# A change to a kernel

A Trainium2 kernel in raw Bass. Each change is traced through the code before it is run; then its result is given, and at the end why.

## The inputs

From the reference program:

~~~python
D_MODEL = 1024
BATCH = 1
SEQ = 512
DEPTH = 1
DEC_BATCH = 8
DEC_SEQ = 8
PAST_LEN = 4096
PAGE_SIZE = 128
GLA_HEADS = 4
GLA_DK = (D_MODEL // 2) // GLA_HEADS
GLA_DV = D_MODEL // GLA_HEADS
GLA_GATE_RANK = 16
GLA_TAU = 16.0
HGRN_EXPAND = 128
HGRN_HEADS = D_MODEL // HGRN_EXPAND
HGRN_DV = D_MODEL // HGRN_HEADS
LB_FLOOR = 1e-20
D_FF = ((8 * D_MODEL // 3 + 255) // 256) * 256
CHUNK = 64
EPS = 1e-6
SPLIT_SIZES = (
    GLA_HEADS * GLA_DK,
    GLA_HEADS * GLA_DK,
    GLA_HEADS * GLA_DV,
    GLA_HEADS * GLA_DV,
    GLA_GATE_RANK,
    HGRN_HEADS * HGRN_EXPAND,
    HGRN_HEADS * HGRN_EXPAND,
    HGRN_HEADS * HGRN_DV,
    HGRN_HEADS * HGRN_DV,
    D_MODEL,
    D_MODEL,
)
D_IN = sum(SPLIT_SIZES)
kernel_name = "gla_hgrn2_parallel_decoder_step"
_drawn_inputs = setup_inputs
def setup_inputs(seed: int = 0) -> dict:
    key = jax.random.key(seed)
    ks = jax.random.split(key, 16)
    f32 = jnp.float32
    nrm = lambda k, s, sc: jax.random.normal(k, s, f32) * sc
    gain = lambda k, s: 1.0 + 0.05 * jax.random.normal(k, s, f32)
    return {
        "x_prompt": nrm(ks[0], (BATCH, SEQ, D_MODEL), 1.0),
        "x_sample": nrm(ks[1], (DEC_BATCH, DEC_SEQ, D_MODEL), 1.0),
        "state_gla": nrm(ks[2], (DEPTH, DEC_BATCH, GLA_HEADS, GLA_DK, GLA_DV), 0.5),
        "state_hgrn": nrm(ks[3], (DEPTH, DEC_BATCH, HGRN_HEADS, HGRN_EXPAND, HGRN_DV), 0.5),
        "norm_mix_pre": gain(ks[4], (DEPTH, D_MODEL)),
        "norm_mix_post": gain(ks[5], (DEPTH, D_MODEL)),
        "norm_ffn_pre": gain(ks[6], (DEPTH, D_MODEL)),
        "norm_ffn_post": gain(ks[7], (DEPTH, D_MODEL)),
        "w_in": nrm(ks[8], (DEPTH, D_MODEL, D_IN), D_MODEL ** -0.5),
        "gla_w_lr2": nrm(ks[9], (DEPTH, GLA_GATE_RANK, GLA_HEADS * GLA_DK), GLA_GATE_RANK ** -0.5),
        "gla_b_lr": nrm(ks[10], (DEPTH, GLA_HEADS * GLA_DK), 0.1),
        "gla_onorm": gain(ks[11], (DEPTH, GLA_DV)),
        "hgrn_lb": nrm(ks[12], (DEPTH, HGRN_HEADS * HGRN_EXPAND), 0.5),
        "hgrn_onorm": gain(ks[13], (DEPTH, HGRN_DV)),
        "w_out": nrm(ks[14], (DEPTH, D_MODEL, D_MODEL), D_MODEL ** -0.5),
        "w_ffn_in": nrm(jax.random.fold_in(ks[15], 0), (DEPTH, D_MODEL, 2 * D_FF), D_MODEL ** -0.5),
        "w_ffn_out": nrm(jax.random.fold_in(ks[15], 1), (DEPTH, D_FF, D_MODEL), D_FF ** -0.5),
    }
def setup_inputs(seed=0):
    import zlib
    import numpy as np
    out = dict(_drawn_inputs(seed))
    spreads = {}
    factors = {}
    for name, (base, spread) in spreads.items():
        noise = np.random.default_rng([zlib.crc32(name.encode()), seed]).standard_normal(out[name].shape)
        drawn = base * np.exp(spread * noise) if base else spread * noise
        out[name] = __import__('jax').numpy.asarray(drawn.astype(out[name].dtype))
    for name, factor in factors.items():
        out[name] = (out[name] * factor).astype(out[name].dtype)
    return out
~~~

## The kernel

This version passes the check below. Parts that the changes do not touch are left out, as marked.

~~~python
from contextlib import ExitStack
import concourse.bass as bass
import concourse.mybir as mybir
ALU = mybir.AluOpType
ACT = mybir.ActivationFunctionType
F32 = mybir.dt.float32
F32R = mybir.dt.float32r
I32 = mybir.dt.int32
P = 128
D = 1024
KT = D // P
TP, NB, SL = 512, 8, 8
TS = NB * SL
T = TP + TS
HT = T // 2
C = 128
NC = TP // C
NT = NC + 1
# ... lines 19 to 27 left out
G = GH
ENDS = [0]
for _w in (512, 512, 1024, 1024, GR, 1024, 1024, 1024, 1024, 1024, 1024):
    ENDS.append(ENDS[-1] + _w)
GQ, GK, GV, GG, GLR, HQ, HF, HI, HG, GA, GB = ENDS[:-1]
UNITS = [(HF, 256, 0), (HF, 256, 1), (GK, 128, 0), (GQ, 128, 0), (HQ, 256, 0), (HQ, 256, 1),
         *[("v", q, q) for q in range(4)],
         (GA, 256, 0), (GG, 256, 0), (GA, 256, 1), (GG, 256, 1),
         (GB, 256, 0), (HG, 256, 0), (GB, 256, 1), (HG, 256, 1)]
NU = len(UNITS)
# ... lines 38 to 43 stand in the diff
KPAIRS = FT // 2
ND = 2 * KPAIRS
ORDER = (NC, 0, 1, 2, 3)
OUT_BANK = ((0, 1, 2, 3, 4), (5, 6, 7, 0, 1))
TURN_BANK = (2, 4, 6, 2, 4)
SET = ((6, 7, 2, 3), (0, 1, 4, 5))
F_BANK = {(0, 4): 6, (0, 0): 7, (0, 1): 2, (0, 2): 3, (0, 3): 0, (1, 4): 1, (1, 0): 4, (1, 1): 5, (1, 2): 6, (1, 3): 7}
# ... lines 51 to 56 left out
PRODUCT_NO = {im: r for r, im in enumerate(PAIR_ORDER)}
# ... lines 58 to 77 left out
NRAW, NSPL = 2, 3
# ... lines 79 to 101 left out
def build(nc, x_prompt, x_sample, state_gla, state_hgrn, norm_mix_pre, norm_mix_post, norm_ffn_pre,
# ... lines 103 to 107 left out
    def sem(name):
        return keep.enter_context(nc.semaphore(name))
    x_hi = sb("x_hi", [P, KT, T], F32R)
    x_lo = sb("x_lo", [P, KT, T], F32R)
    w_raw_t = sb("w_raw_t", [P, NRAW, KT, P])
    w_hi_t = sb("w_hi_t", [P, NSPL, KT, P], F32R)
    w_lo_t = sb("w_lo_t", [P, NSPL, KT, P], F32R)
    ident = sb("ident", [P, P])
    eps_c = sb("eps_c", [P, 1])
    one_c = sb("one_c", [P, 1])
    gain = sb("gain", [P, 2, KT])
    stat = sb("stat", [P, 2, NT])
    h_t = sb("h_t", [P, NT, D])
    ps = keep.enter_context(nc.psum_tensor("ps", [P, 8, 512], F32))
    def proj(u):
        return ps[:, 2 * (u % 2):2 * (u % 2) + 2, 0:HT]
    def out_bank(half, c):
        return ps[:, OUT_BANK[half][c], :]
    def slot(j, name):
        first = 4 + 2 * PLACE[j, name][0]
        return ps[:, first:first + 2, :].rearrange("p a b -> p (a b)")
# ... lines 129 to 132 left out
    w_lo = sem("w_lo")
    low_s = sem("low_s")
    unit_done = sem("unit_done")
    unit_free = sem("unit_free")
    step_done = sem("step_done")
    step_free = [sem("step_free0"), sem("step_free1")]
    small = sem("small")
    consts = sem("consts")
# ... lines 141 to 147 stand in the diff
    turned = sem("turned")
    x_hi_s = sem("x_hi_s")
    x_lo_s = sem("x_lo_s")
    lb_a = sem("lb_a")
    lb_d = sem("lb_d")
    st_in = sem("st_in")
    st_out = sem("st_out")
# ... lines 155 to 180 left out
    win_v, wout_v, wf1_v, wf2_v = v2(w_in), v2(w_out), v2(w_ffn_in), v2(w_ffn_out)
# ... lines 182 to 185 left out
    tok = lambda c: P if c < NC else TS
# ... lines 187 to 189 left out
    def load_unit(eng, u, src, nk=KT):
        eng.dma_start(w_raw_t[:, u % NRAW, 0:nk, :], src).then_inc(w_raw[u % NRAW], 16)
    def rows(t):
        return t.rearrange("p k n -> p (k n)").rearrange("p (a n) -> p a n", a=2)
    def load_out(eng, u):
        half, kp = divmod(u - UB, KT // 2)
        eng.dma_start(rows(w_raw_t[:, u % NRAW, :, :]),
                      wout_v[:, 2 * kp:2 * kp + 2, half * HALF:(half + 1) * HALF]).then_inc(w_raw[u % NRAW], 16)
    def load_values(eng, u, j, q):
        out = rows(w_raw_t[:, u % NRAW, :, :])
        for i, col in enumerate((GV, HI)):
            eng.dma_start(out[:, :, i * DVG:(i + 1) * DVG],
                          win_v[:, 2 * q:2 * q + 2, col + j * DVG:col + (j + 1) * DVG]).then_inc(w_raw[u % NRAW], 16)
# ... lines 203 to 206 left out
    def split_hi(u, nk=KT):
        nc.scalar.activation(w_hi_t[:, u % NSPL, 0:nk, :], w_raw_t[:, u % NRAW, 0:nk, :],
                             ACT.Copy).then_inc(w_hi, 1)
    def split_lo(u, nk=KT):
        nc.vector.tensor_tensor(w_lo_t[:, u % NSPL, 0:nk, :], w_raw_t[:, u % NRAW, 0:nk, :],
                                w_hi_t[:, u % NSPL, 0:nk, :].bitcast(F32), ALU.subtract).then_inc(w_lo, 1)
    def unit_passes(u, out, hi, lo, nk=KT, first=True, last=True, ready=None):
        todo = [(w, x, k) for k in range(nk) for w, x in ((w_lo_t, hi), (w_hi_t, lo), (w_hi_t, hi))]
        for i, (w, x, k) in enumerate(todo):
# ... lines 216 to 221 left out
    xh = lambda k, q: x_hi[:, k, q * HT:(q + 1) * HT]
    xl = lambda k, q: x_lo[:, k, q * HT:(q + 1) * HT]
    merged = sb("merged", [P, KT, T])
    sa = ExitStack()
    A = lambda name, shape, dt=F32: sb(name, shape, dt, sa)
    Am = A("Am", [P, NC * 3, C])
    As = A("As", [P, 3, TS])
    Q = A("Q", [P, 3, T])
    O = A("O", [P, 4, T])
# ... lines 231 to 248 left out
    ones = A("ones", [P, P])
# ... lines 250 to 255 left out
    x_both = A("x_both", [P, KT, P], F32R)
    k_flat = k_t[:, :, :].rearrange("p a b -> p (a b)")
    kblk = [t[:, :, :].rearrange("p a b -> p (a b)")[:, 0:NB * P].rearrange("p (b d) -> p b d", b=NB) for t in (T3, B)]
    over, at = {1: Z[:, :, :]}, 0
    for L in (2, 4, 8, 16, 32, 64, 128):
        blocks = (T if L <= SL else TP) // L
        over[L] = B[:, :, :].rearrange("p a b -> p (a b)")[:, at:at + 3 * blocks].rearrange("p (h n) -> p h n", h=3)
# ... lines 263 to 276 stand in the diff
    def sqo(j, d):
        return E2[:, d, :] if d < 2 else norm_rows(j)[d - 2]
    def rs(j, h):
        return norm_rows(j)[(2, 0, 1)[h]]
    def rs_two(j):
        return Q[:, 0:2, :] if j == G - 1 else k_flat[:, 0:2 * T].rearrange("p (a t) -> p a t", a=2)
    def in_parts(j):
# ... lines 284 to 290 left out
    def out_w(u, hi):
        if u - UB in (3, 4, 5, 7):
            return (xe_hi if hi else xe_lo)[:, {3: 0, 4: 1, 5: 2, 7: 0}[u - UB], 0:D].rearrange("p (a n) -> p a n", a=2)
        slot = (UB + 1 if u == UB + 6 else u) % NSPL
        return rows((w_hi_t if hi else w_lo_t)[:, slot, :, :])
    def out_hi(act, u):
        act.wait_ge(w_raw[u % NRAW], loaded(u))
        act.activation(out_w(u, True), rows(w_raw_t[:, u % NRAW, :, :]), ACT.Copy).then_inc(w_hi, 1)
    def out_lo(dve, u):
        dve.wait_ge(w_hi, u + 1)
        dve.tensor_tensor(out_w(u, False), rows(w_raw_t[:, u % NRAW, :, :]), out_w(u, True).bitcast(F32), ALU.subtract).then_inc(w_lo, 1)
    def out_part(pe, u, c, kk, first, last):
        half, kp = divmod(u - UB, KT // 2)
        k = 2 * kp + kk
        cols = slice(c * P, (c + 1) * P) if c < NC else slice(T - P, T)
        hi, lo = out_w(u, True), out_w(u, False)
        for i, (x, w) in enumerate(((x_hi, lo), (x_lo, hi), (x_hi, hi))):
# ... lines 308 to 313 left out
    def ss_rows(i, b):
        first = TS * (i % 2) + 32 * (b // 4)
        return slice(first, first + 32)
# ... lines 317 to 328 left out
    fa = work[:, 0:2 * T].rearrange("p (a n) -> p a n", a=2)
    fu = work[:, 2 * T:4 * T].rearrange("p (a n) -> p a n", a=2)
    fs = work[:, 4 * T:5 * T]
    part = sb("part", [P, 2, NT])
    blocks = ExitStack()
    block = blocks.enter_context(nc.Block())
    @block.sync
# ... lines 336 to 344 stand in the diff
            sp.dma_start(t, v).then_inc(small, 16)
        for j in range(G):
            for n, (col, width, t) in enumerate(UNITS):
                if j == 0 and n == 0:
                    continue
                u = j * NU + n + 1
                sp.wait_ge(w_lo, u)
                if col == "v":
                    load_values(sp, u, j, t)
                else:
                    first = j * width + col + t * P
                    load_unit(sp, u, win_v[:, :, first:first + P])
        for u in range(UB, UB + 5):
            sp.wait_ge(w_lo, u)
            load_out(sp, u)
    @block.gpsimd
    def _(pool):
        n = 0
        for t in (ident, ones, mask, rowm):
            ins = nc.gpsimd.memset(t[:], 0.0 if t is ident else 1.0)
            ins.then_inc(consts, 1)
            n += 1
        pool.wait_ge(consts, n)
        nc.gpsimd.affine_select(out=ident[:], in_=ident[:], compare_op=ALU.not_equal, fill=1.0, base=0,
                                pattern=[[-1, P]], channel_multiplier=1).then_inc(consts, 1)
        n += 1
        nc.gpsimd.tensor_copy(ones_r[:, :], ones[:, :]).then_inc(consts, 1)
        n += 1
        pool.wait_ge(w_raw[0], loaded(0))
        nc.gpsimd.tensor_copy(w_hi_t[:, 0, :, :], w_raw_t[:, 0, :, :]).then_inc(w_hi, 1)
        pool.wait_ge(w_hi, 1)
        nc.gpsimd.tensor_tensor(w_hi_t[:, 0, :, GR:2 * GR], w_raw_t[:, 0, :, 0:GR], w_hi_t[:, 0, :, 0:GR].bitcast(F32),
                                ALU.subtract).then_inc(low_s, 1)
        pool.wait_ge(low_s, 1)
        nc.gpsimd.tensor_copy(w_hi_t[:, 0, :, 2 * GR:4 * GR], w_hi_t[:, 0, :, 0:2 * GR].bitcast(F32)).then_inc(w_lo, 2)
        pool.wait_ge(w_raw[1], loaded(1))
        nc.gpsimd.tensor_copy(w_hi_t[:, 1, :, :], w_raw_t[:, 1, :, :]).then_inc(w_hi, 1)
        pool.wait_ge(w_hi, 2)
        nc.gpsimd.tensor_tensor(w_lo_t[:, 1, :, :], w_raw_t[:, 1, :, :], w_hi_t[:, 1, :, :].bitcast(F32), ALU.subtract).then_inc(w_lo, 1)
        pool.wait_ge(consts, n)
        for i, L in enumerate(LEVELS):
            m = mask[:, i, :].rearrange("p (a r) -> p a r", r=L)
            nc.gpsimd.affine_select(out=m, in_=m, compare_op=ALU.is_ge, fill=0.0, base=0,
                                    pattern=[[-2 * L, C // 2 // L], [0, L]], channel_multiplier=1).then_inc(consts, 1)
            n += 1
            pool.wait_ge(consts, n)
            nc.gpsimd.affine_select(out=m, in_=m, compare_op=ALU.is_ge, fill=0.0, base=L - 1,
                                    pattern=[[2 * L, C // 2 // L], [0, L]], channel_multiplier=-1).then_inc(consts, 1)
            n += 1
        nc.gpsimd.affine_select(out=rowm[:], in_=rowm[:], compare_op=ALU.is_ge, fill=0.0, base=0,
                                pattern=[[-SL, 2 * NB]], channel_multiplier=1).then_inc(consts, 1)
        n += 1
        pool.wait_ge(consts, n)
        nc.gpsimd.affine_select(out=rowm[:], in_=rowm[:], compare_op=ALU.is_ge, fill=0.0, base=SL - 1,
                                pattern=[[SL, 2 * NB]], channel_multiplier=-1).then_inc(consts, 1)
        n += 1
        pool.wait_ge(consts, n)
        nc.gpsimd.tensor_tensor(rowm[:, 0:NB], rowm[:, 0:NB], rowm[:, NB:2 * NB], ALU.add).then_inc(consts, 1)
        n += 1
        for t in (Am[:], As[:]):
            nc.gpsimd.memset(t, 0.0).then_inc(consts, 1)
            n += 1
        assert n == CONSTS, n
        pool.wait_ge(turned, NT)
# ... lines 409 to 412 left out
        def store_states(j):
# ... lines 414 to 421 left out
            if in_parts(j):
                pool.wait_ge(sq_hi, j + 1)
                for h in (1, 2):
                    nc.gpsimd.tensor_tensor(square_part(j, h, False), norm_rows(j)[h - 1], square_part(j, h, True).bitcast(F32),
                                            ALU.subtract).then_inc(sq_lo, 1)
# ... lines 427 to 429 left out
        def add_squares(j):
            pool.wait_ge(o_sq, j * 4 + 2)
            nc.gpsimd.tensor_tensor(E2[:, 0, :], E2[:, 0, :], E2[:, 1, :], ALU.add).then_inc(sq_sum, 1)
            if in_parts(j):
                pool.wait_ge(sq_sum, summed(j) - 2)
                nc.gpsimd.tensor_copy(square_part(j, 0, True), E2[:, 0, :]).then_inc(sq_sum, 1)
                pool.wait_ge(sq_sum, summed(j) - 1)
# ... lines 437 to 445 stand in the diff
            pool.wait_ge(st_out, j * 80 + 80)
            load_states(j + 1)
        store_states(G - 1)
    @block.scalar
# ... lines 450 to 468 stand in the diff
        split_hi(2)
        act.wait_ge(lb_d, 1)
        act.activation(lb[:, 1, :], lb[:, 1, :], ACT.Exp).then_inc(lb_a, 1)
        act.wait_ge(lb_d, 2)
        act.activation(lb[:, 5, :], lb[:, 5, :], ACT.Ln, scale=-1.0, bias=one_c[:, :]).then_inc(lb_a, 1)
        act.wait_ge(unit_done, 1)
        act.activation(halves(glr[:, :]), glr_out[0:4 * GR], ACT.Copy).then_inc(unit_free, 1)
# ... lines 476 to 480 left out
        def evacuate(j, n):
            src = proj(j * NU + n + 1)
            act.wait_ge(unit_done, j * NU + n + 2)
            if n < 2:
                act.activation(halves(Z[:, 1 + n, :]), src, ACT.Copy).then_inc(unit_free, 1)
            elif n == 2:
                act.activation(halves(K[:, 0, :]), src, ACT.Copy).then_inc(unit_free, 1)
            elif n < 6:
                act.activation(halves(Q[:, n - 3, :]), src, ACT.Copy,
                               scale=float(P) ** -0.5 if n == 3 else 1.0).then_inc(unit_free, 1)
            elif n % 2 == 0:
                act.wait_ge(gate_s, j * 4 + (n - GATE0) // 2 + 1)
                act.activation(halves(E2[:, 0, :]), src, ACT.Sigmoid).then_inc(unit_free, 1)
            else:
                act.activation(halves(E2[:, 1, :]), src, ACT.Sigmoid)
                act.activation(halves(Gt[:, (n - GATE0) // 2, :]), src, ACT.Copy).then_inc(unit_free, 1)
                act.drain().then_inc(gate_in, 1)
        def spread(h):
            for b in range(NB):
                ins = act.activation(kblk[h][:, b, :], k_t[:, NC, h * P:(h + 1) * P], ACT.Copy, scale=rowm[:, b:b + 1])
            ins.then_inc(kblk_s, 1)
        def values(j, i):
# ... lines 503 to 505 left out
            else:
                act.wait_ge(unit_done, j * NU + GATE0 + 1)
            if c < NC:
                ins = act.activation(v_t[:, c, :], ps[:, V_BANK[c], :], ACT.Copy)
# ... lines 510 to 513 left out
            else:
                act.activation(v_swap_t[0:TS, :], ps[TS:P, V_BANK[c], :], ACT.Copy)
                act.activation(v_swap_t[TS:P, :], ps[0:TS, V_BANK[c], :], ACT.Copy).then_inc(v_swap, 1)
        def output(j, d):
            freed(act.activation(O[:, d, :], step(j, f"o{d}")[:, 0:T], ACT.Copy), j, f"o{d}")
        def squares(j, d0):
            act.drain()
            for d in (d0, d0 + 1):
                act.activation(sqo(j, d), O[:, d, :], ACT.Square)
                act.drain().then_inc(o_sq, 1)
            if d0 == 2 and in_parts(j):
                for h in (1, 2):
                    ins = act.activation(square_part(j, h, True), norm_rows(j)[h - 1], ACT.Copy)
                ins.then_inc(sq_hi, 1)
        def norm(j, heads):
            for h in heads:
                s = step(j, f"norm{h}")
                freed(act.activation(halves(rs(j, h)), s.rearrange("p (a b) -> p a b", a=2)[:, :, 0:HT], ACT.Ln, scale=1.0 / (DVG if h == 0 else P), bias=eps_c[:, :]), j, f"norm{h}")
            act.drain()
            for h in heads:
                act.activation(rs(j, h), rs(j, h), ACT.Exp, scale=-0.5).then_inc(rst, 1)
        def decays(j):
            s = step(j, "decay")
            freed(act.activation(halves(Z[:, 0, :]), s.rearrange("p (a b) -> p a b", a=2)[:, :, 0:HT],
                                 ACT.Identity, bias=blr4[:, j:j + 1]), j, "decay")
# ... lines 539 to 541 left out
            act.activation(T3[:, :, :], T3[:, :, :], ACT.Exp, scale=-1.0)
            act.drain()
            act.activation(T3[:, :, :], T3[:, :, :], ACT.Ln, bias=one_c[:, :]).then_inc(z_abs, 1)
        def early_hi(k):
            act.activation(x_hi[:, k, :], merged[:, k, :], ACT.Copy).then_inc(m_hi, 1)
        def keys(j):
            act.wait_ge(l_dve, j + 1)
            act.activation(Z[:, 0, :], B[:, 0, :], ACT.Exp, scale=1.0 / TAU)
# ... lines 550 to 561 left out
        for j, n in SLOTS[:G * NU]:
            if j < G:
                u = j * NU + n + 3
                act.wait_ge(w_raw[u % NRAW], loaded(u))
                act.wait_ge(unit_done, u - 2)
# ... lines 567 to 580 left out
            if j < G:
# ... lines 582 to 591 left out
                if n == 15:
                    turn_k(j)
                    if j == 0:
                        act.wait_ge(consts, CONSTS)
# ... lines 596 to 633 left out
        for k in range(KT - 2, KT):
            act.wait_ge(merged_s, G + 1 + k - (KT - 2))
            early_hi(k)
    @block.vector
    def _(dve):
        dve.memset(eps_c[:, :], EPS)
        dve.memset(one_c[:, :], 1.0)
        dve.memset(stat[:, :, :], 1.0).then_inc(setup, 1)
        dve.drain().then_inc(unit_free, 1)
        dve.drain().then_inc(step_free[0], 1)
# ... lines 644 to 664 stand in the diff
        dve.tensor_tensor(lb[:, 1, :], gain[:, 1, :], gain[:, 1, :], ALU.subtract).then_inc(lb_d, 1)
        dve.wait_ge(lb_a, 1)
        dve.reciprocal(lb[:, 2, :], lb[:, 1, :])
        dve.drain()
        dve.tensor_tensor(lb[:, 1, :], lb[:, 1, :], lb[:, 2, :], ALU.mult)
        dve.drain()
        dve.tensor_tensor(lb[:, 3, :], lb[:, 1, :], lb[:, 1, :], ALU.subtract)
# ... lines 672 to 685 left out
        def log_decays(j):
            dve.wait_ge(z_abs, j + 1)
            dve.scalar_tensor_tensor(B[:, :, :], Z[:, :, :], 0.0, T3[:, :, :], ALU.min, ALU.subtract)
# ... lines 689 to 691 left out
            dve.tensor_tensor(K[:, 1:3, :], B[:, 1:3, :], Z[:, 1:3, :], ALU.subtract).then_inc(l_dve, 1)
        def block_decays(j):
# ... lines 694 to 697 left out
            for L in LEVELS:
                n = over[2 * L].shape[2]
                two = over[L][:, :, 0:2 * n].rearrange("p h (n b) -> p h n b", b=2)
                dve.tensor_tensor(over[2 * L].rearrange("p h (n o) -> p h n o", o=1), two[:, :, :, 0:1], two[:, :, :, 1:2], ALU.mult)
# ... lines 702 to 704 left out
        def level_next(j, i):
# ... lines 706 to 719 left out
            dve.tensor_tensor(qf, qf, first.broadcast_to(shape), ALU.mult)
            ins = dve.tensor_tensor(kf, kf, behind.broadcast_to(shape), ALU.mult)
            ins.then_inc(lvl if i < NL - 1 else qs, 1)
        def level_take(j, i):
# ... lines 724 to 736 left out
            ins = dve.copy_predicated(
                Am[:, :, :].rearrange("p h (a b) -> p h a b", b=2 * L)[:, :, :, L:2 * L],
                m.broadcast_to([P, 3 * NC, n, L]),
                s[:, 0:3 * NC * C // 2].rearrange("p (h a r) -> p h a r", a=n, r=L))
            if L <= 4:
                n = TS // 2 // L
# ... lines 743 to 758 left out
        def gate(j, t):
# ... lines 760 to 762 left out
            dve.scalar_tensor_tensor(Gt[:, t, :], Gt[:, t, :], onm[:, min(t, 2):min(t, 2) + 1], E2[:, 0, :],
                                     ALU.mult, ALU.mult).then_inc(gate_s, 1)
# ... lines 765 to 782 left out
        def sample_states(j, i):
# ... lines 784 to 786 left out
            for b, o in state_places(i):
                st = ssg[:, b, :] if h == 0 else ssh[:, b, h - 1, :]
                ins = dve.scalar_tensor_tensor(st, st, dec[:, h, NC + b:NC + b + 1],
                                               s[:, o:o + w], ALU.mult, ALU.add)
            freed(ins, j, f"ss{i}")
            dve.drain().then_inc(ss_s, 1)
        def early_lo(k):
            dve.wait_ge(m_hi, k + 1)
            dve.tensor_tensor(x_lo[:, k, :], merged[:, k, :], x_hi[:, k, :].bitcast(F32), ALU.subtract).then_inc(m_lo, 1)
        def gated(j, d):
            dve.wait_ge(o_sq, j * 4 + d + 2)
            dve.tensor_tensor(O[:, d:d + 2, :], O[:, d:d + 2, :], Gt[:, d:d + 2, :], ALU.mult)
            dve.drain()
        for j, n in SLOTS:
            if j < G:
# ... lines 802 to 805 left out
                if n == GATE0:
                    dve.wait_ge(v_swap, j + 1)
                    freed(dve.tensor_tensor(v_t[:, NC, :], ps[:, V_BANK[NC], :], v_swap_t, ALU.add), j, "v")
# ... lines 809 to 812 left out
                if n == 7:
                    if j == 0:
                        dve.wait_ge(consts, CONSTS)
                    diagonal(j)
                    dve.tensor_tensor(Q[:, :, :], Q[:, :, :], Z[:, :, :], ALU.mult).then_inc(lvl, 1)
# ... lines 818 to 825 left out
            if 0 < j < G:
# ... lines 827 to 835 left out
                if n == 4:
                    dve.wait_ge(rst, (j - 1) * 3 + 2)
                    dve.tensor_tensor(O[:, 2:4, :], O[:, 2:4, :], rs_two(j - 1), ALU.mult)
                if n == 5:
                    dve.wait_ge(rst, (j - 1) * 3 + 3)
                    dve.tensor_tensor(O[:, 0:2, :], O[:, 0:2, :], rs(j - 1, 0).rearrange("p (o t) -> p o t", o=1).broadcast_to([P, 2, T]), ALU.mult)
                    dve.drain()
                    dve.tensor_tensor(merged[:, 2 * j - 2:2 * j, :], O[:, 0:2, :], O[:, 2:4, :], ALU.add).then_inc(merged_s, 1)
# ... lines 844 to 846 left out
        for k in range(2, KT - 2):
# ... lines 848 to 859 left out
        dve.tensor_tensor(O[:, 2:4, :], O[:, 2:4, :], rs_two(G - 1), ALU.mult)
        dve.wait_ge(rst, (G - 1) * 3 + 3)
        for i in range(2):
            dve.tensor_tensor(O[:, i, :], O[:, i, :], rs(G - 1, 0), ALU.mult)
            if i == 1:
                early_lo(KT - 2)
            dve.drain()
            dve.tensor_tensor(merged[:, KT - 2 + i, :], O[:, i, :], O[:, 2 + i, :], ALU.add).then_inc(merged_s, 1)
# ... lines 868 to 896 stand in the diff
            pe.wait_ge(step_free[where], uses + 1)
            if name == "decay":
                for q in range(2):
                    m = nc.tensor.matmul(s[:, q * 512:q * 512 + HT], wlr4[2 * GR * q:2 * GR * (q + 1), j * P:(j + 1) * P],
                                         glr[2 * GR * q:2 * GR * (q + 1), q * HT:(q + 1) * HT], start=True, stop=True)
            elif name == "diag":
                pe.wait_ge(qk_in, j + 1)
                for a in range(3 * NT):
                    c, h = divmod(a, 3)
                    for t in range(0, tok(c), STRIP):
                        cols = slice(c * C + t, c * C + t + STRIP)
                        m = nc.tensor.matmul(s[t:t + STRIP, a * STRIP:(a + 1) * STRIP], K[:, h, cols], Q[:, h, cols], start=True, stop=True)
            elif name[:5] == "level":
# ... lines 910 to 925 left out
                if L <= 4:
                    for h in range(3):
                        o = 3 * NC * C // 2 + h * TS // 2
                        for t in range(0, TS, STRIP):
                            m = nc.tensor.matmul(s[t:t + STRIP, o + t // 2:o + (t + STRIP) // 2], K[:, h, TP + t:TP + t + STRIP],
                                                 second(Q[:, h, TP + t:TP + t + STRIP], L), start=True, stop=True)
            elif name[:2] == "kt":
# ... lines 933 to 935 left out
                for a in (range(8) if i == 0 else range(8, 3 * NT)):
                    c, h = divmod(a, 3)
                    m = nc.tensor.transpose(s[0:tok(c), (a % 8) * P:(a % 8 + 1) * P], K[:, h, c * P:c * P + tok(c)], ident[:, :])
            elif name[:2] == "ds":
                i = int(name[2:])
                pe.wait_ge(k_tok, j + 1)
                for c in (2 * i, 2 * i + 1):
                    for h, (a, b) in enumerate(((0, 256), (256, 384), (384, 512))):
                        o = (c % 2) * 512
                        m = nc.tensor.matmul(s[:, o + a:o + b], k_t[:, c, h * P:(h + 1) * P], v_t[:, c, a:b], start=True, stop=True)
            elif name[0] == "o":
                d = int(name[1:])
                h = head_of[d]
                cols = slice(d * P, (d + 1) * P)
# ... lines 950 to 966 left out
            elif name[:4] == "norm":
# ... lines 968 to 970 left out
                elif in_parts(j):
# ... lines 972 to 975 left out
                if j == 0 and h == 0:
                    pe.wait_ge(consts, CONSTS)
                for q in range(2):
                    half = slice(q * HT, (q + 1) * HT)
                    if in_parts(j):
                        for hi in (False, True):
                            m = nc.tensor.matmul(s[:, q * 512:q * 512 + HT], ones_r[:, :], square_part(j, h, hi)[:, half], start=not hi, stop=hi)
                    else:
                        m = nc.tensor.matmul(s[:, q * 512:q * 512 + HT], ones[:, :], sqo(j, (0, 2, 3)[h])[:, half], start=True, stop=True)
            elif name in ("ss0", "ss2"):
# ... lines 986 to 996 left out
            elif name in ("ss1", "ss3"):
                return
            m.then_inc(step_done, 1)
        def value_unit(j, q):
            u = j * NU + V0 + q + 1
            pe.wait_ge(w_lo, u + 2)
# ... lines 1003 to 1005 left out
            hi, lo = (rows(t[:, u % NSPL, :, :]) for t in (w_hi_t, w_lo_t))
            for i, c in enumerate(V_ORDER):
# ... lines 1008 to 1013 left out
                for kk in range(2):
                    k = 2 * q + kk
                    if c < NC:
                        todo += [(x_hi[:, k, tokens(c)], lo[:, kk, :]), (x_lo[:, k, tokens(c)], hi[:, kk, :]), (x_hi[:, k, tokens(c)], hi[:, kk, :])]
                    else:
                        todo += [(x_both[:, k, :], lo[:, kk, :]), (x_both[:, k, :], hi[:, kk, :])]
                for t, (x, w) in enumerate(todo):
                    m = nc.tensor.matmul(ps[:, V_BANK[c], :], x, w, start=q == 0 and t == 0, stop=q == 3 and t == len(todo) - 1)
                if q == 3 and i < NT - 1:
                    m.then_inc(v_done, 1)
            m.then_inc(unit_done, 1)
# ... lines 1025 to 1036 stand in the diff
                for c in range(NC):
                    for kk in range(2):
                        out_part(nc.tensor, UB + n, c, kk, n == 0 and kk == 0, kk == 1)
            for h, name in slot_steps(j, n):
                do_step(h, name)
    a32_flat = a32[:, :, :].rearrange("p k n -> p (k n)")
    merged_flat = merged[:, :, :].rearrange("p k n -> p (k n)")
    def place(row, n, first=0):
        return a32_flat[:, row * T + first:row * T + first + n]
    g_post = place(0, D)
    g_pre = place(2, D)
    hn = place(4, 3 * D).rearrange("p (s d) -> p s d", s=3)
    msq = place(10, D)
    mt = a32[:, FT - KT:FT, :]
    quarter = lambda ap: ap.rearrange("p (k n) -> p k n", k=KT // 2)
    sums = {"s1": quarter(place(4, 2 * T, 2 * D)), "s2": quarter(place(12, 2 * T)), "s3": quarter(place(0, 2 * T)),
            "s4": quarter(place(2, 2 * T))}
    x_raw = {"a11": mt[:, 0:4, 0:HT], "a12": mt[:, 4:8, 0:HT], "a21": mt[:, 0:4, HT:T], "a22": mt[:, 4:8, HT:T]}
    def operand(name, hi):
        at = X_PLACE[name]
        if at < 4:
            return (x_hi if hi else x_lo)[:, 2 * at:2 * at + 2, :].rearrange("p a n -> p (a n)").rearrange("p (k n) -> p k n", k=4)
        return quarter((xe_hi if hi else xe_lo)[:, at - 4, :])
    raw_even = merged_flat[:, 0:2 * D].rearrange("p (u k n) -> p u k n", u=2, k=KT)
    w_sums = merged_flat[:, 2 * D:4 * D].rearrange("p (s k n) -> p s k n", s=4, k=4)
    def raw_pair(i):
        return w_raw_t[:, :, :, :] if i % 2 == 1 else raw_even
    def ring(slot, hi):
        if slot < NSPL:
            return (w_hi_t if hi else w_lo_t)[:, slot, :, :]
        return (w2_hi if hi else w2_lo)[:, 0:KT, :]
    def group(i, g, hi):
        if g == "g1":
            return (w2_hi if hi else w2_lo)[:, KT:KT + 4, :]
# ... lines 1071 to 1080 left out
    def bank(i, m):
        return ps[:, SET[i % 2][BANK[m]], 0:HT]
# ... lines 1083 to 1086 left out
        before = mine[mine.index((i, g)) - 1]
# ... lines 1088 to 1093 left out
    m_half0 = work[:, 0:NT * HALF].rearrange("p (t n) -> p t n", t=NT)
# ... lines 1095 to 1166 left out
    def _(sp):
        def load_pair(i, u, first):
            sp.dma_start(raw_pair(i)[:, u, :, :], wf1_v[:, :, first:first + P]).then_inc(pair_raw[i % 2], 16)
        def load_rows(n):
            half, kp = divmod(n, KPAIRS)
            sp.dma_start(rows(w_raw_t[:, n % NRAW, :, :]),
                         wf2_v[:, 2 * kp:2 * kp + 2, half * HALF:(half + 1) * HALF]).then_inc(d_raw[n % NRAW], 16)
        sp.wait_ge(m_lo, KT // 2)
        load_pair(0, 0, 0)
        load_pair(0, 1, FF)
        for u in range(UB + 5, UC):
            sp.wait_ge(w_lo, u)
            load_out(sp, u)
            if u == UB + 5:
                sp.wait_ge(step_done, NO[G - 1, "o3"] + 1)
                sp.dma_start(g_post, norm_mix_post.partition_broadcast(P).rearrange("p o d -> p (o d)")).then_inc(g_post_in, 16)
        sp.wait_ge(st_out, 80 * G)
        for c in range(NT):
            sp.dma_start(h_t[0:tok(c), c, :], xp_v[c] if c < NC else xs_v).then_inc(h_in[c], 16)
        sp.wait_ge(merged_s, G + 2)
        sp.dma_start(g_pre, norm_ffn_pre.partition_broadcast(P).rearrange("p o d -> p (o d)")).then_inc(g_pre_in, 16)
        sp.wait_ge(w_lo, UC)
        load_pair(1, 1, FF + P)
        sp.wait_ge(w_lo, UC + 1)
# ... lines 1191 to 1196 left out
        sp.dma_start(g_last, norm_ffn_post.partition_broadcast(P).rearrange("p o d -> p (o d)")).then_inc(g_in, 16)
# ... lines 1198 to 1200 left out
        for n in range(2, ND):
            sp.wait_ge(d_lo, n - 1)
            load_rows(n)
        for i, t in enumerate(ORDER):
            n = tok(t)
            out = yp_v[t] if t < NC else ys_v
            sp.wait_ge(y_front, i + 1)
            sp.dma_start(out[:, 0:HALF], f_half[0:n, t, :]).then_inc(y_out, 16)
            sp.wait_ge(y_back, i + 1)
            sp.dma_start(out[:, HALF:D], f_back[t][0:n, :]).then_inc(y_out, 16)
        sp.wait_ge(y_out, 2 * 16 * NT)
    @block.gpsimd
    def _(pool):
        for i, g in FIRST:
            if (i, g) == (0, "g0"):
                pool.wait_ge(unit_done, UB + 3)
# ... lines 1217 to 1223 left out
    def _(act):
        act.wait_ge(unit_done, UB + 2)
# ... lines 1226 to 1228 left out
        def out_square(half, c):
            n = tok(c)
            act.wait_ge(out_done, NT * half + c + 1)
            act.activation(msq[0:n, 0:HALF], out_bank(half, c)[P - n:P, :], ACT.Square, accum_out=part[0:n, half, c:c + 1]).then_inc(m_sq, 1)
            act.drain()
        def root(c, src, bias, done):
# ... lines 1235 to 1237 left out
            act.activation(stat[0:n, 1, c:c + 1], stat[0:n, 1, c:c + 1], ACT.Exp, scale=-0.5).then_inc(done, 1)
# ... lines 1239 to 1249 left out
        def x_copy(c):
            act.wait_ge(h_turn, c + 1)
            act.activation(mt[:, :, c * P:c * P + tok(c)], turned_tile(c), ACT.Copy).then_inc(x_tok, 1)
        def first_x_hi(x):
            act.drain()
            act.activation(operand(x, True), x_raw[x], ACT.Copy).then_inc(a_hi, 1)
        def front(i):
# ... lines 1257 to 1259 left out
            act.activation(fa[:, i % 2, HT:T], bank(i, "m1"), ACT.Copy).then_inc(m1_s, 1)
        def corner(i):
            act.wait_ge(product, PRODUCT_NO[i, "m2"] + 1)
            act.activation(fa[:, i % 2, 0:HT], bank(i, "m2"), ACT.Copy).then_inc(c11_s, 1)
        def sum_hi(k, x):
            act.wait_ge(s_rest, k)
            act.activation(operand(x, True), sums[x], ACT.Copy).then_inc(xs_hi, 1)
        def group_hi(i, g):
# ... lines 1268 to 1272 left out
            act.activation(group(i, g, True), group_raw(i, g), ACT.Copy).then_inc(g_hi, 1)
# ... lines 1274 to 1302 left out
        act.activation(operand("s2", True)[:, :, 0:XM], sums["s2"][:, :, 0:XM], ACT.Copy).then_inc(s_hi, 1)
# ... lines 1304 to 1306 left out
        act.activation(operand("s2", True)[:, :, XM:HT], sums["s2"][:, :, XM:HT], ACT.Copy).then_inc(xs_hi, 1)
        sum_hi(1, "s1")
        sum_hi(2, "s3")
        act.activation(operand("a22", True), x_raw["a22"], ACT.Copy).then_inc(xs_hi, 1)
# ... lines 1311 to 1327 left out
        def rows_hi(n):
# ... lines 1329 to 1333 left out
            act.activation(d_ring(n, True), w_raw_t[:, n % NRAW, :, :], ACT.Copy).then_inc(d_hi, 1)
        def act_hi(n):
# ... lines 1336 to 1339 left out
            for kk in range(2):
# ... lines 1341 to 1343 left out
                act.activation(act_tile(n, kk)[:, 0:T], a32[:, k, :], ACT.Copy).then_inc(k_hi, 1)
# ... lines 1345 to 1356 left out
        def squares(half):
            for i, t in enumerate(ORDER):
# ... lines 1359 to 1364 left out
                else:
                    act.wait_ge(f_done, 4 * half + 1)
                    act.activation(f_two[0:TS, 1, :], src[TS:2 * TS, :], ACT.Copy).then_inc(s_lo, 1)
                    act.wait_ge(s_sum, half + 1)
                    src = f_half[:, t, :] if half == 0 else f_two[:, 0, :]
                act.activation(junk[half][0:n, t, :], src[0:n, :], ACT.Square, accum_out=part[0:n, half, t:t + 1]).then_inc(sq_s, 1)
# ... lines 1371 to 1373 left out
                else:
                    act.activation(stat[0:n, 1, t:t + 1], part[0:n, 1, t:t + 1], ACT.Ln, scale=1.0 / D, bias=stat[0:n, 0, t:t + 1])
                    act.drain()
                    act.activation(stat[0:n, 1, t:t + 1], stat[0:n, 1, t:t + 1], ACT.Exp, scale=-0.5).then_inc(y_rms, 1)
# ... lines 1378 to 1385 left out
    def _(dve):
        def group_lo(i, g):
# ... lines 1388 to 1391 left out
            dve.tensor_tensor(group(i, g, False), group_raw(i, g), group(i, g, True).bitcast(F32),
                              ALU.subtract).then_inc(first_lo if (i, g) in FIRST else g_lo, 1)
        def weight_sums(i, parts=(0, 1, 2)):
            q = raw_pair(i).rearrange("p u (s k) n -> p (u s) k n", s=2)
            if 0 in parts:
                dve.wait_ge(pair_raw[i % 2], 32 * (i // 2 + 1))
                dve.tensor_tensor(w_sums[:, 0:2, :, :], q[:, 2:4, :, :], q[:, 0:3:2, :, :], ALU.subtract).then_inc(t_s, 1)
                dve.drain()
            if 1 in parts:
                dve.tensor_tensor(w_sums[:, 2, :, :], q[:, 3, :, :], w_sums[:, 0, :, :], ALU.subtract).then_inc(t_s, 1)
                dve.drain()
                dve.tensor_tensor(w_sums[:, 3, :, :], q[:, 1, :, :], w_sums[:, 2, :, :], ALU.subtract).then_inc(t_s, 1)
        def operand_lo(x):
            src = x_raw[x] if x in x_raw else sums[x]
            dve.tensor_tensor(operand(x, False), src, operand(x, True).bitcast(F32), ALU.subtract).then_inc(xs_lo, 1)
# ... lines 1407 to 1411 left out
        def half_gain(half, c, out, done):
            n = tok(c)
            dve.wait_ge(m_sq, NT * half + c + 1)
            dve.tensor_tensor(out, out_bank(half, c)[P - n:P, :], g_post[P - n:P, half * HALF:(half + 1) * HALF], ALU.mult).then_inc(done, 1)
        def normed(c):
            n = tok(c)
            dve.wait_ge(h_rms, c + 1)
            dve.scalar_tensor_tensor(hn[0:n, c % 3, :], h_t[0:n, c, :], stat[0:n, 1, c:c + 1], g_pre[0:n, :],
                                     ALU.mult, ALU.mult).then_inc(hn_s, 1)
# ... lines 1421 to 1429 left out
        def new_h(c):
# ... lines 1431 to 1439 left out
            dve.scalar_tensor_tensor(h_t[0:n, c, HALF:D], back, stat[0:n, 1, c:c + 1], h_t[0:n, c, HALF:D],
                                     ALU.mult, ALU.add).then_inc(h_s, 1)
# ... lines 1442 to 1468 left out
        x_sum("s2", sums["s1"], ALU.subtract, x_raw["a11"], main).then_inc(s_main, 1)
# ... lines 1470 to 1475 left out
        x_sum("s2", sums["s1"], ALU.subtract, x_raw["a11"], rest).then_inc(s_rest, 1)
        dve.wait_ge(xs_hi, 1)
        s2_lo(rest).then_inc(xs_lo, 1)
        x_sum("s3", x_raw["a11"], ALU.subtract, x_raw["a21"], whole).then_inc(s_rest, 1)
# ... lines 1480 to 1483 left out
        dve.tensor_tensor(sums["s4"], x_raw["a12"], sums["s2"], ALU.subtract).then_inc(s_rest, 1)
# ... lines 1485 to 1487 left out
        def gated(i):
            dve.wait_ge(sig_s, i + 1)
            dve.drain()
            dve.tensor_tensor(a32[:, i, :], fs, fu[:, i % 2, :], ALU.mult).then_inc(act_s, 1)
        def upper_sum(i):
            dve.wait_ge(m1_s, i + 1)
            add_up(i, "m6", fu[:, i % 2, 0:HT], fa[:, i % 2, HT:T]).then_inc(u2_s, 1)
        def lower_sum(i):
            dve.drain()
            add_up(i, "m7", fu[:, i % 2, HT:T], fu[:, i % 2, 0:HT]).then_inc(v_s, 1)
        def lower_right(i):
            dve.drain()
            add_up(i, "m5", fu[:, i % 2, HT:T], fu[:, i % 2, HT:T]).then_inc(c22_s, 1)
        def lower_left(i):
            add_up(i, "m4", fa[:, i % 2, HT:T], fu[:, i % 2, 0:HT]).then_inc(c21_s, 1)
        def upper_right(i):
            dve.drain()
            add_up(i, "m3", fu[:, i % 2, 0:HT], fu[:, i % 2, 0:HT]).then_inc(c12_s, 1)
        def rows_lo(n):
            dve.wait_ge(d_hi, n + 1)
            dve.tensor_tensor(d_ring(n, False), w_raw_t[:, n % NRAW, :, :], d_ring(n, True).bitcast(F32), ALU.subtract).then_inc(d_lo, 1)
        def act_lo(n):
            for kk in range(2):
                k, t = 2 * (n % KPAIRS) + kk, act_tile(n, kk)
                dve.wait_ge(k_hi, 2 * n + kk + 1)
                dve.tensor_tensor(t[:, T + TS:2 * T], a32[:, k, 0:TP], t[:, 0:TP].bitcast(F32), ALU.subtract).then_inc(k_lo, 1)
                dve.tensor_tensor(t[:, T:T + TS], a32[:, k, TP:T], t[:, TP:T].bitcast(F32), ALU.subtract).then_inc(k_lo, 1)
# ... lines 1515 to 1556 left out
        def first_half():
            for i, t in enumerate(ORDER):
                n = tok(t)
                if t == NC:
# ... lines 1561 to 1563 left out
                    dve.tensor_tensor(f_half[0:n, t, :], f_half[0:n, t, :], g_last[0:n, 0:HALF], ALU.mult).then_inc(f_free, 1)
                else:
                    dve.wait_ge(sq_s, i + 1)
                    dve.tensor_tensor(f_half[:, t, :], f_bank(0, t), g_last[:, 0:HALF], ALU.mult).then_inc(f_free, 1)
        def second_half():
            for i, t in enumerate(ORDER):
# ... lines 1570 to 1577 left out
                dve.scalar_tensor_tensor(f_half[0:n, t, :], f_half[0:n, t, :], stat[0:n, 1, t:t + 1], h_t[0:n, t, 0:HALF],
                                         ALU.mult, ALU.add).then_inc(y_front, 1)
                dve.drain()
                dve.scalar_tensor_tensor(f_back[t][0:n, :], f_back[t][0:n, :], stat[0:n, 1, t:t + 1], h_t[0:n, t, HALF:D],
                                         ALU.mult, ALU.add).then_inc(y_back, 1)
# ... lines 1583 to 1591 left out
    def _(pe):
# ... lines 1593 to 1601 left out
        for kp in range(3):
            for kk in range(2):
                ins = out_part(nc.tensor, UB + kp, NC, kk, kp == 0 and kk == 0, kk == 1)
            ins.then_inc(unit_done, 1)
        for u in (UB + 4, UB + 5):
            pe.wait_ge(w_lo, u + 2)
            for kk in range(2):
                out_part(nc.tensor, u, 0, kk, u == UB + 4 and kk == 0, kk == 1)
        pe.wait_ge(w_lo, UB + 5)
        for kk in range(2):
            pe.wait_ge(m_lo, KT - 1 + kk)
# ... lines 1613 to 1617 left out
        pe.wait_ge(w_lo, UB + 8)
# ... lines 1619 to 1621 left out
        pe.wait_ge(w_lo, UB + 9)
# ... lines 1623 to 1734 left out
~~~

## The check

Each version is built for the chip and then run in the instruction-level simulator with its race detector on. The run must end, and the outputs must be finite and agree with the reference within bounds. A version can fail by a data race, a semaphore race, a deadlock, NaN or inf, wrong values, a read of memory that it has not written, or a refusal by the build. The simulator fills memory that was never written with NaN and refuses most reads of bytes that still belong to an earlier tile.

## Change 1, to the kernel above

~~~diff
--- before.py
+++ after.py
@@ -38,6 +38,10 @@
 V0, GATE0 = 6, 10
 V_ORDER = (0, 1, 4, 2, 3)
 V_BANK = {0: 2, 1: 3, 4: 4, 2: 0, 3: 1}
+X_BANK = (0, 4, 2, 0, 6)
+X_PARTS = ((0, 0, P), (1, 0, P), (2, 0, HT - 2 * P), (2, HT - 2 * P, P), (3, 0, P), (4, 0, TS))
+NX = len(X_PARTS)
+FIRST_X = 3
 UB = 1 + G * NU
 UC = UB + D // P
 HALF = D // 2
@@ -141,7 +145,7 @@
     setup = sem("setup")
     x_in = [sem(f"x_in{c}") for c in range(NT)]
     gain_in = sem("gain_in")
-    gain_diag = sem("gain_diag")
+    sum_1 = sem("sum_1")
     gain_row = sem("gain_row")
     squared = sem("squared")
     scaled = sem("scaled")
@@ -263,14 +267,19 @@
         at += 3 * blocks
     assert at <= 3 * T
     xt = [h_t[:, c, :] for c in range(NT)]
-    gains = O[:, :, :].rearrange("p a b -> p (a b)")[:, 0:D].rearrange("p (k n) -> p k n", k=KT)
     gain_rows = ps[:, 6:8, :].rearrange("p a b -> p (a b)")
     glr_out = ps[:, 4:6, 0:HT]
     def turned_x(c):
-        return ps[:, 2 * (c % 3):2 * (c % 3) + 2, :].rearrange("p a b -> p (a b)").rearrange("p (k t) -> p k t", k=KT)[:, :, 0:tok(c)]
+        bank = X_BANK[c]
+        if c == NC:
+            return ps[:, bank, :].rearrange("p (k t) -> p k t", k=KT)
+        return ps[:, bank:bank + 2, :].rearrange("p a b -> p (a b)").rearrange("p (k t) -> p k t", k=KT)
     def tokens(c):
         return slice(c * P, c * P + tok(c))
     v_swap_t = h_t[:, NC, 0:4 * P]
+    x_cols = lambda i: slice(X_PARTS[i][0] * P + X_PARTS[i][1], X_PARTS[i][0] * P + X_PARTS[i][2])
+    x_turned = lambda i: turned_x(X_PARTS[i][0])[:, :, X_PARTS[i][1]:X_PARTS[i][2]]
+    square_1 = O[:, :, :].rearrange("p a b -> p (a b)")[:, 0:D]
     square = v_t[:, :, :].rearrange("p a b -> p (a b)")[:, 0:D]
     def norm_rows(j):
         return [Q[:, i, :] for i in range(3)] if j == G - 1 else [k_flat[:, i * T:(i + 1) * T] for i in range(3)]
@@ -336,9 +345,10 @@
     def _(sp):
         sp.dma_start(gain[:, 0, :], norm_mix_pre).then_inc(gain_in, 16)
         for c in range(NT):
+            if c == 3:
+                load_unit(sp, 0, win_v[:, :, GLR:GLR + P])
+                load_unit(sp, 1, win_v[:, :, UNITS[0][0]:UNITS[0][0] + P])
             sp.dma_start(xt[c][0:tok(c), :], xp_v[c] if c < NC else xs_v).then_inc(x_in[c], 16)
-        load_unit(sp, 0, win_v[:, :, GLR:GLR + P])
-        load_unit(sp, 1, win_v[:, :, UNITS[0][0]:UNITS[0][0] + P])
         for t, v in ((gain[:, 1, :], hgrn_lb),
                      (onm[:, 0:2], gla_onorm), (onm[:, 2:3], hgrn_onorm), (blr4[:, :], gla_b_lr),
                      *((wlr4[i * GR:(i + 1) * GR, :], gla_w_lr2.rearrange("o r d -> (o r) d")) for i in range(4))):
@@ -437,9 +447,9 @@
                 nc.gpsimd.tensor_tensor(square_part(j, 0, False), E2[:, 0, :], square_part(j, 0, True).bitcast(F32),
                                         ALU.subtract).then_inc(sq_sum, 1)
         load_states(0)
-        pool.wait_ge(x_hi_s, NT)
+        pool.wait_ge(x_hi_s, NX)
         nc.gpsimd.tensor_copy(x_both[:, :, 0:TS], x_hi[:, :, TP:T].bitcast(F32)).then_inc(both_s, 1)
-        pool.wait_ge(x_lo_s, NT)
+        pool.wait_ge(x_lo_s, NX)
         nc.gpsimd.tensor_copy(x_both[:, :, TS:P], x_lo[:, :, TP:T].bitcast(F32)).then_inc(both_s, 1)
         for j in range(G - 1):
             store_states(j)
@@ -450,19 +460,34 @@
     def _(act):
         act.preload_act_table_set("natural_log_exp_and_others")
         act.wait_ge(setup, SETUP)
-        for i in range(NT + 2):
-            if i < NT:
-                n = tok(i)
-                act.wait_ge(x_in[i], 16)
-                act.activation(square[0:n, :], xt[i][0:n, :], ACT.Square, accum_out=stat[0:n, 0, i:i + 1])
-                act.drain()
-                act.activation(stat[0:n, 1, i:i + 1], stat[0:n, 0, i:i + 1], ACT.Ln, scale=1.0 / D, bias=eps_c[0:n, :])
-                act.drain()
-                act.activation(stat[0:n, 1, i:i + 1], stat[0:n, 1, i:i + 1], ACT.Exp, scale=-0.5).then_inc(squared, 1)
-            if i >= 2:
-                c = i - 2
-                act.wait_ge(turned, c + 1)
-                act.activation(x_hi[:, :, tokens(c)], turned_x(c), ACT.Copy).then_inc(x_hi_s, 1)
+        def square_sum(c):
+            n = tok(c)
+            act.wait_ge(x_in[c], 16)
+            act.activation(square[0:n, :], xt[c][0:n, :], ACT.Square, accum_out=stat[0:n, 0, c:c + 1])
+        def inverse_root(c0, c1):
+            n = tok(c0)
+            act.drain()
+            act.activation(stat[0:n, 1, c0:c1], stat[0:n, 0, c0:c1], ACT.Ln, scale=1.0 / D, bias=eps_c[0:n, :])
+            act.drain()
+            act.activation(stat[0:n, 1, c0:c1], stat[0:n, 1, c0:c1], ACT.Exp, scale=-0.5).then_inc(squared, c1 - c0)
+        def main_part(i):
+            act.wait_ge(turned, X_PARTS[i][0] + 1)
+            act.activation(x_hi[:, :, x_cols(i)], x_turned(i), ACT.Copy).then_inc(x_hi_s, 1)
+        square_sum(0)
+        inverse_root(0, 1)
+        square_sum(2)
+        act.wait_ge(sum_1, 1)
+        inverse_root(1, 3)
+        main_part(0)
+        square_sum(3)
+        inverse_root(3, 4)
+        main_part(1)
+        main_part(2)
+        main_part(3)
+        square_sum(NC)
+        inverse_root(NC, NT)
+        main_part(4)
+        main_part(5)
         act.wait_ge(small, 16 * 8)
         act.wait_ge(w_raw[2 % NRAW], loaded(2))
         act.wait_ge(w_lo, 3)
@@ -644,21 +669,29 @@
         dve.drain().then_inc(step_free[1], 1)
         dve.drain().then_inc(gate_s, 1)
         dve.drain().then_inc(merged_s, 1)
-        dve.wait_ge(consts, 5)
-        dve.wait_ge(gain_in, 16)
-        dve.tensor_tensor(gains, ident[:, :].rearrange("p (o n) -> p o n", o=1).broadcast_to([P, KT, P]),
-                          gain[:, 0, :].rearrange("p (k o) -> p k o", o=1).broadcast_to([P, KT, P]), ALU.mult).then_inc(gain_diag, 1)
+        def scale_x(c):
+            n = tok(c)
+            dve.wait_ge(squared, c + 1)
+            dve.scalar_tensor_tensor(xt[c][0:n, :], xt[c][0:n, :], stat[0:n, 1, c:c + 1], gain_rows[0:n, :],
+                                     ALU.mult, ALU.mult).then_inc(scaled, 1)
+        def rest_part(i):
+            dve.wait_ge(x_hi_s, i + 1)
+            dve.tensor_tensor(x_lo[:, :, x_cols(i)], x_turned(i), x_hi[:, :, x_cols(i)].bitcast(F32), ALU.subtract).then_inc(x_lo_s, 1)
+        dve.wait_ge(x_in[1], 16)
+        dve.drain()
+        dve.scalar_tensor_tensor(square_1, xt[1], 1.0, xt[1], ALU.mult, ALU.mult, accum_out=stat[:, 0, 1:2]).then_inc(sum_1, 1)
         dve.wait_ge(gain_row, 1)
-        for i in range(NT + 2):
-            if i < NT:
-                n = tok(i)
-                dve.wait_ge(squared, i + 1)
-                dve.scalar_tensor_tensor(xt[i][0:n, :], xt[i][0:n, :], stat[0:n, 1, i:i + 1], gain_rows[0:n, :],
-                                         ALU.mult, ALU.mult).then_inc(scaled, 1)
-            if i >= 2:
-                c = i - 2
-                dve.wait_ge(x_hi_s, c + 1)
-                dve.tensor_tensor(x_lo[:, :, tokens(c)], turned_x(c), x_hi[:, :, tokens(c)].bitcast(F32), ALU.subtract).then_inc(x_lo_s, 1)
+        scale_x(0)
+        scale_x(1)
+        scale_x(2)
+        rest_part(0)
+        rest_part(1)
+        rest_part(2)
+        scale_x(3)
+        rest_part(3)
+        scale_x(NC)
+        rest_part(4)
+        rest_part(5)
         dve.wait_ge(small, 16 * 8)
         dve.wait_ge(w_hi, 3)
         split_lo(2)
@@ -868,29 +901,45 @@
         early_lo(KT - 1)
     @block.tensor
     def _(pe):
-        pe.wait_ge(gain_diag, 1)
+        pe.wait_ge(gain_in, 16)
         pe.wait_ge(consts, 5)
-        for k in range(2):
-            m = nc.tensor.matmul(gain_rows[:, k * HALF:(k + 1) * HALF], ones[:, :], gains[:, 4 * k:4 * k + 4, :], start=True, stop=True)
+        for k in range(KT):
+            m = nc.tensor.transpose(gain_rows[:, k * P:(k + 1) * P], gain[:, 0, k:k + 1].broadcast_to([P, P]), ident[:, :])
         m.then_inc(gain_row, 1)
-        for c in range(NT):
+        def turn_x(c):
             n = tok(c)
-            if c >= 3:
-                pe.wait_ge(x_lo_s, c - 2)
-                for _ in range(4):
-                    nc.tensor.matmul(ps[:, 3 * (c - 3), 0:P], ones[:, :], ones[:, :], start=True, stop=True)
             pe.wait_ge(scaled, c + 1)
             for k in range(KT):
                 m = nc.tensor.transpose(turned_x(c)[:, k, :], xt[c][0:n, k * P:(k + 1) * P], ident[0:n, 0:n])
             m.then_inc(turned, 1)
-        pe.wait_ge(w_lo, 2)
-        for q in range(2):
-            pe.wait_ge(x_lo_s, 3 if q == 0 else NT)
+        def low_rank(q):
             for k in range(KT):
                 for x in (x_lo, x_hi):
                     m = nc.tensor.matmul(glr_out[:, q, :], w_hi_t[:, 0, k, :], x[:, k, q * HT:(q + 1) * HT],
                                          start=k == 0 and x is x_lo, stop=k == KT - 1 and x is x_hi)
-        m.then_inc(unit_done, 1)
+            return m
+        def first_unit(q):
+            for k in range(KT):
+                for n, (w, x) in enumerate(((w_lo_t, xh), (w_hi_t, xl), (w_hi_t, xh))):
+                    m = nc.tensor.matmul(proj(1)[:, q, :], w[:, 1, k, :], x(k, q), start=k == 0 and n == 0, stop=k == KT - 1 and n == 2)
+            return m
+        turn_x(0)
+        turn_x(1)
+        turn_x(2)
+        pe.wait_ge(x_lo_s, 1)
+        for _ in range(4):
+            nc.tensor.matmul(ps[:, 0, 0:P], ones[:, :], ones[:, :], start=True, stop=True)
+        pe.wait_ge(w_lo, 2)
+        pe.wait_ge(x_lo_s, FIRST_X)
+        low_rank(0)
+        turn_x(3)
+        turn_x(NC)
+        pe.wait_ge(x_lo_s, FIRST_X + 1)
+        pe.wait_ge(w_lo, 3)
+        first_unit(0)
+        pe.wait_ge(x_lo_s, NX)
+        low_rank(1).then_inc(unit_done, 1)
+        first_unit(1).then_inc(unit_done, 1)
         def do_step(j, name):
             s = slot(j, name)
             where, uses = PLACE[j, name]
@@ -1025,12 +1074,12 @@
         for j, n in SLOTS:
             if j < G and V0 <= n < GATE0:
                 value_unit(j, n - V0)
-            elif j < G:
+            elif 0 < j < G or j == 0 and n > 0:
                 u = j * NU + n + 1
                 pe.wait_ge(unit_free, u)
                 pe.wait_ge(w_lo, u + 2)
                 unit_passes(u, proj(u), xh, xl).then_inc(unit_done, 1)
-            elif n < 3:
+            elif j == G and n < 3:
                 pe.wait_ge(unit_free, UB)
                 pe.wait_ge(m_lo, 2 * n + 2)
                 pe.wait_ge(w_lo, UB + n + 2)
~~~

### Trace

1. Hunks in order.
 - Constants: `X_BANK`, six `X_PARTS`, `NX` = 6, `FIRST_X` = 3.
 - Semaphore `gain_diag` becomes `sum_1`.
 - `turned_x` takes new banks; `x_cols`, `x_turned` and `square_1` (in `O`) are new; `gains` goes.
 - SP: units 0 and 1 load before chunk 3.
 - Pool: waits on `x_hi_s` and `x_lo_s` go from 5 to 6.
 - ACT: square sums, roots and hi parts are unrolled.
 - DVE: the gain diagonal goes; a square sum for chunk 1 and `rest_part` appear.
 - PE: gain rows by transpose; `low_rank` and `first_unit` in halves, interleaved with `turn_x`.
 - Slot loop: (0, 0) no longer runs `unit_passes`.

2. Index arithmetic. HT = 288, so the parts are chunk 0 [0,128), chunk 1 [128,256), chunk 2 [256,288), chunk 2 [288,384), chunk 3 [384,512) and sample [512,576). `FIRST_X` = 3 covers columns 0 to 287, exactly the first half. Banks: chunk 0 in 0-1, chunk 1 in 4-5, chunk 2 in 2-3, chunk 3 in 0-1, sample in 6 (8 × 64 = 512 fp32, one bank). `gain_rows` has 6-7, `glr_out` 4-5, `proj(1)` 2-3. Source and destination shapes agree, for part 3 both [128, 8, 96].

3. Gain rows. Is `gain[:, 0, k:k+1].broadcast_to([P, P])` transposed into the right thing? out[i, j] = in[j, i] = gain[j, k], the same row as ones times the diagonal. PE waits `gain_in` 16 and `consts` 5, which covers the loaded gain, `ones` and the finished `ident`. Each 128-column piece stays in one bank (k = 0..3 in 6, 4..7 in 7). A zero step on the transposed input is an ordinary element step; no partition rule is touched.

4. Chunk 1's sum of squares on DVE. `dve.wait_ge(x_in[1], 16)` orders the DMA; the earlier `stat` memset is separated by drains. `square_1` is 1024 of 2304 columns of `O`, whose later ACT writer has waited `sum_1`. Both inputs are `xt[1]`, so they start in one quadrant. The accumulator is taken as a sum; the Trainium skill does not say which operation combines it here, and nothing printed contradicts a sum. ACT waits `sum_1`, drains, then reads `stat[:, 0, 1:3]`. `squared` goes 1, 3, 4, 5, so `scale_x(1)` (2) and `scale_x(2)` (3) are both met by the increment of two, after both columns are written.

5. Can the chain stall? ACT: sum 0, root 0, sum 2, `sum_1`, roots 1-2, part 0 (`turned` 1), sum 3, root 3, parts 1, 2, 3 (`turned` 2, 3, 3), sample root, part 4 (`turned` 4), part 5 (`turned` 5). DVE: `sum_1`, `gain_row`, scales 0-2, rests 0-2, scale 3 (`squared` 4), rest 3 (`x_hi_s` 4), sample scale (`squared` 5), rests 4 and 5. PE: gain rows, turns 0-2, `x_lo_s` 1, dummy matmuls, `w_lo` 2, `x_lo_s` 3, `low_rank(0)`, turn 3 (`scaled` 4), sample turn (`scaled` 5), `x_lo_s` 4, `w_lo` 3, `first_unit(0)`, `x_lo_s` 6, the rest. Pool's weight splits need only the two early loads. No cycle appears.

6. PSUM reuse by PE. The dummy matmuls and turn 3 write banks 0-1 after `x_lo_s` 1, when both readers of chunk 0 are done. `low_rank(0)` writes bank 4 after `x_lo_s` 3, which includes part 1. The sample turn writes bank 6 after `scaled` 5, the last reader of `gain_rows`. `first_unit(0)` writes bank 2 after `x_lo_s` 4, when both parts of chunk 2 are read. `low_rank(1)` and `first_unit(1)` write banks 5 and 3, freed by the same counts. All closed by printed waits.

7. Accumulation groups and counts. Each half sits in its own bank, with `start` on its first matmul and `stop` on its last, so no open group loses its bits. `unit_done` becomes 1 after `low_rank(1)` and 2 after `first_unit(1)`, as `evacuate(0, 0)` expects. The dropped `unit_free` 1 wait was met by the initial DVE drain. Unit 2 still waits `unit_free` 2. For (0, 0) neither branch fires, while `slot_steps` still runs. Could DVE's `split_lo(2)` meet the `w_lo` 3 wait? It needs `w_hi` 3, which ACT gives only after `w_lo` 3; ordered.

8. Now the two readers of each turned chunk. In the old code ACT and DVE alternated on whole chunks: while DVE subtracted chunk c, ACT was on chunk c+1 in other banks. Now parts 2 and 3 share chunk 2, banks 2 and 3, all 128 partitions. ACT issues `main_part(2)` then `main_part(3)` with only `turned` 3 between them. DVE's `rest_part(2)` waits `x_hi_s` 3, given by `main_part(2)`, and reads `x_turned(2)` from banks 2-3. Does anything hold `main_part(3)` until `rest_part(2)` ends, or the reverse? ACT waits on no `x_lo_s`; `rest_part(2)` waits for no fourth `x_hi_s`. Neither is ordered against the other.

9. Do the schedules actually overlap? Part 1 is 1024 elements per partition, part 2 is 256 and part 3 is 768. After `main_part(1)` ends, DVE can spend about a microsecond on `rest_part(1)`; ACT finishes part 2 in roughly 0.4 µs and reads part 3 for most of the next. `rest_part(2)` then begins about when `main_part(3)` is still reading. An overlap is likely, not just conceivable.

10. Is read against read a hazard? The bytes are disjoint (columns 0-31 against 32-127 of each k), so no data dependence exists. The Trainium skill's PSUM page says that ScalarE and VectorE reading one bank × quadrant at once raises `PSUM_COLLISION`, disjoint columns included, with wrong read data. The kernel elsewhere avoids it: `half_gain` waits `m_sq` before reading `out_bank(half, c)`, and `first_half` waits `sq_s` before `f_bank(0, t)`, although neither product uses the sum of squares. Those waits serve as bank ordering. The new split has no such wait.

11. Remaining places. `rest_part(3)` follows `main_part(3)` by `x_hi_s` 4, and `main_part(4)` is in banks 0-1. `rest_part(4)` in 0-1 may meet `main_part(5)` in 6, a different bank. `scale_x(3)` reads 6-7 while ACT is in 2-3. Pool's counts of 6 match six increments. Chunk 2 is the only shared pair.

12. Weighing: values, counts, deadlock and PE reuse all close. The one open place is ACT `main_part(3)` against DVE `rest_part(2)` in banks 2 and 3, unordered and likely overlapping. The forecast is a PSUM bank conflict; the doubt left is whether the detector reports two reads of disjoint columns.

Verdict before the run: it fails with a data race (chance of passing: 33 in 100).

### Result

The version failed with a data race.

~~~text
PsumBankConflict: PSUM bank conflict (core 0): DVE READ(ps) and the earlier Activation READ(ps) both use PSUM bank 2, partitions 0-31, and nothing orders them: the earlier instruction is Activation instruction #13 and engine DVE is only synchronized with Activation instructions through #12.
Prior Instruction I-404 : ACT Activation wait:S[turned]>=3 out=[dt.float32r@x_hi_set+288:[[4608, 128], [576, 8], [1, 96]]] in=[dt.float32@ps_set+1056:[[4096, 128], [128, 8], [1, 96]], 0, 1, 0] func=ActivationFunctionType.Copy  update:S[x_hi_s]++1
Current Instruction I-1187 : DVE TensorTensor wait:S[x_hi_s]>=3 out=[dt.float32r@x_lo_set+256:[[4608, 128], [576, 8], [1, 32]]] in=[dt.float32@ps_set+1024:[[4096, 128], [128, 8], [1, 32]], dt.float32@x_hi_set+256:[[4608, 128], [576, 8], [1, 32]]] op=AluOpType.subtract  update:S[x_lo_s]++1
~~~

## Trying a fix

Steps 8 and 10 found it: I-404 is `main_part(3)` (columns 288-383), I-1187 is `rest_part(2)` (256-287), both reading bank 2; its wait of 3 orders only through Activation #12. A repair must hold `rest_part(2)` until `x_hi_s` is 4, keeping ACT's order.

~~~diff
--- before.py
+++ after.py
@@ -687,4 +687,5 @@
         rest_part(0)
         rest_part(1)
+        dve.wait_ge(x_hi_s, 4)
         rest_part(2)
         scale_x(3)
~~~

The fourth `x_hi_s` increment comes when `main_part(3)` completes, so DVE reads banks 2 and 3 only afterwards. No deadlock follows: `main_part(3)` needs `turned` 3 and `squared` 4 work, none of it dependent on `x_lo_s` 3. No count changes. The remaining risk is a fault the early stop hid, chiefly how the `accum_out` of `scalar_tensor_tensor` combines, or a wait in the left-out lines. That leaves a pass more likely than not. Chance of passing: 84 in 100.

The patched version passed the check.

The patched version passes the check; it was not run on a chip. The added `dve.wait_ge(x_hi_s, 4)` cures the fault: DVE first reads banks 2 and 3 after `main_part(3)`. It gives up the overlap of `rest_part(2)` with that copy. `low_rank(0)` needs columns 0 to 287 but now also waits for it. The try says that a repair must hold `rest_part(2)`, which is too strong. By the printed waits, ACT could instead wait for `x_lo_s` 3 before `main_part(3)`.

## Why change 1 failed

The deciding rule is in the message and the Trainium skill's PSUM page: two engines may not access one bank × quadrant at once, reads included, even at disjoint columns. The earlier kernel had one copy per chunk, and ACT's next chunk stood in other banks.

On a chip, by that page, an overlap raises `PSUM_COLLISION` and mostly returns wrong read data. Whether these two reads overlap in time was not run.

The trace in hindsight. The forecast was right. Step 8 decided it, and step 10 supplied the bank rule; both hold. Step 9 is an estimate: 256 and 768 elements are right, but the overlap was not run, and the detector needed only the missing order. Step 10's use of `sq_s` as bank ordering rests partly on a guess, since the line that first sets `src` in the second `squares` is left out. Step 4 assumed how the accumulator combines; the patched version keeps that line and passes, so the simulator accepts it. The result settles step 12's doubt: two reads of disjoint columns are reported.

To carry over. Two engines' accesses to one PSUM bank in the same 32-partition quadrant need an order between them, two reads included, even where the columns are disjoint. When the evacuation of one PSUM tile is split into parts that two engines both read, check that the first engine's next part and the second engine's previous part are ordered wherever they share a bank and quadrant.
